# A change to a kernel

A Trainium2 kernel in raw Bass. Each change is traced through the code before it is run; then its result is given, and at the end why.

## The inputs

From the reference program:

~~~python
D_MODEL = 1024
BATCH = 1
SEQ = 512
DEPTH = 2
GRID_W = 64
CTX_LEN = 256
D_MIX = D_MODEL
BRANCH_W = D_MIX // 2
A_HEADS = 8
A_QK = BRANCH_W // (2 * A_HEADS)
A_V = 2 * A_QK
CONV_W = 3
C_HEADS = 8
C_HEAD_DIM = BRANCH_W // C_HEADS
NA_KH = 8
NA_KW = 16
D_GROUPS = 8
D_GROUP_W = BRANCH_W // D_GROUPS
Q_BLOCK = 128
ROPE_BASE = 10000.0
EPS = 1e-6
N_EVEN = (DEPTH + 1) // 2
N_ODD = DEPTH // 2
EVEN_IN = 8 * BRANCH_W
ODD_IN = 6 * BRANCH_W
DEPTH_2 = 1
SSD_HEADS = 8
SSD_HEAD_DIM = 64
SSD_D = SSD_HEADS * SSD_HEAD_DIM
SSD_GROUPS = 2
SSD_STATE = 128
SSD_CONV = 4
SSD_CHUNK = 128
SSD_CONV_DIM = SSD_D + 2 * SSD_GROUPS * SSD_STATE
SSD_COLS = SSD_D + SSD_CONV_DIM + SSD_HEADS
RWKV_HEADS = 8
RWKV_HEAD_DIM = 64
RWKV_D = RWKV_HEADS * RWKV_HEAD_DIM
DECAY_LORA = 64
AAA_LORA = 64
GATE_LORA = 128
RWKV_COLS = 3 * RWKV_D + DECAY_LORA + AAA_LORA + GATE_LORA
RWKV_GN_EPS = 64e-5
D_MIX_2 = SSD_D + RWKV_D
D_IN = SSD_COLS + RWKV_COLS
D_FF = 2816
FFN_CONV = 3
NORM_EPS = 1e-6
def setup_inputs(seed=0):
    out = dict(first_inputs(seed))
    for name, value in second_inputs(seed + 1).items():
        if name != "x":
            out[name + "_2"] = value
    return out
def setup_inputs(seed=0):
    import zlib
    import numpy as np
    out = dict(_drawn_inputs(seed))
    spreads = {}
    factors = {'lam_a': 8.0,
     'rpb_c': 6.343,
     'ssd_conv_b_2': 3.525,
     'ssd_d_2': 3.027,
     'rwkv_w2_2': 8.0,
     'rwkv_a0_2': 4.118,
     'rwkv_k_k_2': 3.667,
     'rwkv_k_a_2': 2.803,
     'rwkv_ln_w_2': 3.634,
     'rwkv_ln_b_2': 8.0,
     'ffn_conv_b_2': 3.793}
    for name, (base, spread) in spreads.items():
        noise = np.random.default_rng([zlib.crc32(name.encode()), seed]).standard_normal(out[name].shape)
        drawn = base * np.exp(spread * noise) if base else spread * noise
        out[name] = __import__('jax').numpy.asarray(drawn.astype(out[name].dtype))
    for name, factor in factors.items():
        out[name] = (out[name] * factor).astype(out[name].dtype)
    return out
~~~

## The kernel

This version passes the check below. Parts that the changes do not touch are left out, as marked.

~~~python
import math
from contextlib import ExitStack
import concourse.bass as bass
import numpy as np
from concourse import mybir
F32 = mybir.dt.float32
F32R = mybir.dt.float32r
ALU = mybir.AluOpType
ACT = mybir.ActivationFunctionType
AX = mybir.AxisListType
P = 128
D = 1024
KD = D // P
S = 512
# ... lines 15 to 20 left out
FT = BW // P
# ... lines 22 to 81 left out
class Ring:
    def __init__(self, env, name, source, chunks, parts, ahead=False):
        self.env, self.nc, self.source, self.chunks, self.parts = env, env.nc, source, chunks, parts
# ... lines 85 to 90 left out
    def prefetch(self, eng):
        for s in range(2):
            eng.dma_start(self.env.raw[s][:], self.source[s]).then_inc(self.env.raw_in[s], 16)
    def load(self, sp, c, s):
        sp.wait_ge(self.lo_done, c - 1)
        src = self.source[bass.ds(c, 1)].rearrange("a p k n -> (a p) k n")
# ... lines 97 to 104 left out
    def prefetch_next(self, sp, following):
        for s in range(2):
            sp.wait_ge(self.lo_done, self.chunks - (self.chunks - 1 - s) % 2)
            sp.dma_start(self.env.raw[s][:], following.source[s]).then_inc(self.env.raw_in[s], 16)
    def slot(self, c, s):
        return self.parts[s] if len(self.parts) == 2 else self.parts[c]
    def hi(self, act, i, s, freed=None):
        act.wait_ge(self.env.raw_in[s], self.base[s] + 16 + 16 * i)
        if freed is not None:
            act.wait_ge(*freed)
        self.nc.scalar.copy(self.slot(2 * i + s, s)[:, 0], self.env.raw[s][:]).then_inc(self.hi_done, 1)
# ... lines 116 to 150 left out
def stage_out(env, name, streams, mix, ring, wide, next_ring, lead, home_free, junk):
# ... lines 152 to 170 left out
    with nc.Block() as block:
        @block.sync
        def _(sp):
            for s in range(2):
                sp.wait_ge(ring.lo_done, ring.chunks - 1 + s)
                sp.dma_start(env.raw[s][:], next_ring.source[s]).then_inc(env.raw_in[s], 16)
# ... lines 177 to 183 left out
        def _(act):
# ... lines 185 to 207 left out
            def hi(i):
                act.wait_ge(affine_done, i + 1)
                nc.scalar.copy(part(0, i), back(i)).then_inc(hi_done, 1)
            split(0)
            split(1)
            ring.hi(act, 1, 0)
            split(2)
            ring.hi(act, 1, 1)
            for i in range(3, tiles):
                split(i)
            for i in range(0, tiles, 2):
                if i == tiles - 2:
                    for s in range(2):
                        next_ring.hi(act, 0, s, home_free and (product, home_free))
# ... lines 222 to 228 left out
                if i < tiles - 2:
                    hi(i)
                norm(i + 1)
                if i == tiles - 2:
                    hi(i)
                hi(i + 1)
# ... lines 235 to 264 left out
                pe.wait_ge(lo_done, lead_tokens // P)
                for k in range(KD):
                    if (n, k) == (0, FT):
                        turn(tiles - 2)
                    if (n, k) == (lead_chunks, 2):
                        turn(tiles - 1)
                    for i, (wp, tp) in enumerate(PASSES):
                        nc.tensor.matmul(
                            bank(env, n, lead_tokens), next_ring.parts[c][:, wp, k, f * P : (f + 1) * P], env.tok[:, tp, k, 0:lead_tokens],
                            start=k == 0 and i == 0, stop=k == KD - 1 and i == 2)
        @block.vector
        def _(dve):
            st = Steps(dve, step)
            def split(i):
                for g in range(2):
                    dve.wait_ge(mix_hi, 2 * i + g + 1)
                    hi = env.tok[:, 0, g * FT : (g + 1) * FT, cols(i)].bitcast(F32)
                    nc.vector.tensor_tensor(env.tok[:, 1, g * FT : (g + 1) * FT, cols(i)], mix[g][:, :, cols(i)], hi, ALU.subtract).then_inc(mix_lo, 1)
            def residual(i):
                x, t, _at, gate = jobs[i][0:4]
                r = ss[:, i, 1:2]
                dve.wait_ge(squared, done[i, 0])
                nc.vector.tensor_scalar(ss[:, i, 0:1], ss[:, i, 0:1], EPS, None, ALU.add).then_inc(based, 1)
                dve.wait_ge(root_ready, i + 1)
                st.link(nc.vector.reciprocal(r, r))
                nc.vector.scalar_tensor_tensor(out(i), out(i), r, gate, ALU.mult, ALU.mult).then_inc(gated, 1)
                dve.wait_ge(gated, i + 1)
                nc.vector.tensor_tensor(x[:, t, :], out(i), x[:, t, :], ALU.add).then_inc(added, 1)
            def invert(i):
                q = ss[:, i, 2:3]
                dve.wait_ge(reroot, i + 1)
                nc.vector.reciprocal(q, q).then_inc(inverse, 1)
            def affine(i):
                gain, shift = jobs[i][4:]
                dve.wait_ge(turned, i + 1)
                m = nc.vector.tensor_tensor(back(i), back(i), wide_column(gain), ALU.mult)
                if shift is not None:
                    st.link(m)
                    m = nc.vector.tensor_tensor(back(i), back(i), wide_column(shift), ALU.add)
                m.then_inc(affine_done, 1)
            def lo(i):
                dve.wait_ge(affine_done, i + 1)
                dve.wait_ge(hi_done, i + 1)
                nc.vector.tensor_tensor(part(1, i), back(i), part(0, i).bitcast(F32), ALU.subtract).then_inc(lo_done, 1)
            for i in range(tiles):
                split(i)
            for i in range(0, tiles, 2):
                residual(i)
                invert(i)
                residual(i + 1)
                affine(i)
                if i < tiles - 2:
                    lo(i)
                invert(i + 1)
                affine(i + 1)
                if i == tiles - 2:
                    lo(i)
                lo(i + 1)
E_Z, E_Q, E_K, E_GA, E_BG = range(5)
EVEN_CHUNKS = 10, 4
MOD_FIRST, MOD_LATE, MW = 8, 16, CW // 4
def mod_product(env, b, cond, slot):
    for k in range(KD):
        for j in range(4):
            m = env.nc.tensor.matmul(
                env.PS[32 * j : 32 * (j + 1), b * BANK : b * BANK + MW], cond[:, k, :], slot[:, k, j * MW : (j + 1) * MW],
                start=k == 0, stop=k == KD - 1)
    return m
def mod_columns(env, b, mod_row, chunks):
    halves = env.ident[:].rearrange("p (k x) -> p k x", x=2 * 32)
    for i, n in enumerate(chunks):
        for h in range(2):
            out = env.PS[h * MW : (h + 1) * MW, b * BANK + 4 * i : b * BANK + 4 * (i + 1)].rearrange("p (k r) -> p k r", r=2)
            m = env.nc.tensor.matmul(out, mod_row[:, n * MW : (n + 1) * MW], halves[:, :, 32 * h : 32 * h + 2], start=True, stop=True)
    return m
def mod_rows(env, b, mod_row, first, r):
    for i in range(2):
        out = bank(env, b + i).rearrange("p (c j x) -> p c j x", c=2, j=4)
        rows = mod_row[:, (first + 2 * i) * MW : (first + 2 * i + 2) * MW].rearrange("p (c x) -> p c x", x=MW)
        for j in range(4):
# ... lines 345 to 351 stand in the diff
        eng.dma_start(out[b : b + 8], source[b + 8 : b + 16]).then_inc(arrived, 16)
        eng.dma_start(out[b + 8 : b + 16], source[b : b + 8]).then_inc(arrived, 16)
def stage_even_front(env, ring, pT, vN, taps):
    nc, A = env.nc, env.A
    COPIED, MULTIPLIED = EVEN_CHUNKS
    SLOTS = 4
    TILES = 2 * (COPIED + MULTIPLIED)
    with ExitStack() as ctx:
        sem = lambda n: env.semaphore("front_" + n)
        sb = lambda n, shape: ctx.enter_context(nc.sbuf_tensor("front_" + n, shape, F32))
        cond, npre = sb("cond", [P, KD, 32]), sb("npre", [P, 2, KD, 2])
        lam, lam_t, lam_s, ss = sb("lam", [P, 4, A_QK]), sb("lam_t", [P, A_QK]), sb("lam_s", [P, 2]), sb("ss", [P, NT])
        slots = [nc.alloc_sbuf_tensor_at(f"front_w{s}", [P, KD, CW], F32, offset=env.tok_at + s * KD * CW * 4) for s in range(SLOTS)]
        flat = pT[:].rearrange("p n t -> p (n t)")
        xs = flat[:, 0 : NT * D].rearrange("p (t d) -> p t d", d=D)
        turned_x = flat[:, NT * D : 2 * NT * D].rearrange("p (k t) -> p k t", t=ST)
        xs_turned = flat[:, 0 : NT * D].rearrange("p (k t) -> p k t", t=ST)
        late = flat[:, 2 * NT * D : 2 * NT * D + KD * CW].rearrange("p (k n) -> p k n", n=CW)
        v_flat = vN[:].rearrange("p t c -> p (t c)")
# ... lines 371 to 376 stand in the diff
        w_in = [sem(f"w_mod_in{s}") for s in range(SLOTS)]
        mod_ready, mod_added, cols_ready, affine = sem("mod_ready"), sem("mod_added"), sem("cols_ready"), sem("affine")
        lam_dot, lam_exp, step = sem("lam_dot"), sem("lam_exp"), sem("step")
        squares, mean_ready, root_ready, scaled, turned, raw_even, raw_odd = (
            sem("squares"), sem("mean"), sem("root"), sem("scaled"), sem("turned"), sem("raw_even"), sem("raw_odd"))
        normed, hi_done, lo_pool, lo_dve = sem("normed"), sem("hi_done"), sem("lo_pool"), sem("lo_dve")
        late_in, late_ready, late_added, late_cols, late_affine, rows_ready, rows_read = (
            sem("late_in"), sem("late_ready"), sem("late_added"), sem("late_cols"), sem("late_affine"), sem("rows_ready"), sem("rows_read"))
        tile_ready, x_out, c_out, gate_done, v_ready, v_out = (
            sem("tile_ready"), sem("x_out"), sem("c_out"), sem("gate_done"), sem("v_ready"), sem("v_out"))
        SMALL = 16 * 7
        streams = [(env.X, TX, 0, 0), (env.CX, TC, TX, 1)]
        each = [(x, t, t0 + t) for x, n, t0, _r in streams for t in range(n)]
        order = (0, 4, 1, 5, 2, 3)
        jobs = [(s, k) for k in range(KD) for s in streams]
        x_bank, c_bank = lambda n: bank(env, n % 3), lambda n: bank(env, 3 + n % 2, L)
        vjobs = [(s, t) for s in range(2) for t in range(NT)]
        job_cols = lambda j: slice(jobs[j][0][2] * P, (jobs[j][0][2] + jobs[j][0][1]) * P)
        job_raw = lambda j: turned_x[:, jobs[j][1], job_cols(j)]
        job_norm = lambda j: xs_turned[:, jobs[j][1], job_cols(j)]
        on_pool = lambda j: (j // 2 + j % 2) % 2 == 0
        job_part = lambda j, part: env.tok[:, part, jobs[j][1], job_cols(j)]
        with nc.Block() as block:
            @block.sync
            def _(sp):
                def weights(c):
                    sp.dma_start(env.raw[c % 2][:], A["w_in_even"][c]).then_inc(env.raw_in[c % 2], 16)
                sp.dma_start(cond[:], A["cond"]).then_inc(cond_in, 16)
                sp.dma_start(env.X[:], A["x"].rearrange("(t p) d -> p t d", p=P)).then_inc(x_in, 16)
                sp.dma_start(env.CX[:], A["ctx"].rearrange("(t p) d -> p t d", p=P)).then_inc(c_in, 16)
                for s in range(SLOTS):
                    sp.dma_start(slots[s][:], A["w_mod"][s]).then_inc(w_in[s], 16)
                weights(0)
                for n in range(SLOTS, MOD_FIRST):
                    sp.wait_ge(mod_ready, n - SLOTS + 1)
                    sp.dma_start(slots[n % SLOTS][:], A["w_mod"][n]).then_inc(w_in[n % SLOTS], 16)
                weights(1)
                for n, l in enumerate((0, 0, 1)):
                    sp.dma_start(env.gate[n], A["norm_post"][l].partition_broadcast(P)).then_inc(gates_in, 16)
                for c in range(2, ring.chunks):
                    sp.wait_ge(ring.lo_done, c - 1)
                    weights(c)
                    for p in (2 * c - 4, 2 * c - 3):
                        if p < MOD_LATE:
# ... lines 421 to 435 stand in the diff
                    pool.wait_ge(hi_done, j + 1)
                    pool.wait_ge(normed, j + 1)
                    nc.gpsimd.tensor_tensor(job_part(j, 1), job_norm(j), job_part(j, 0).bitcast(F32), ALU.subtract).then_inc(lo_pool, 1)
                ring.lo(pool, 0, 0)
                for j in filter(on_pool, range(len(jobs))):
                    lo(j)
                for c in range(1, ring.chunks):
                    ring.lo(pool, c, c % 2)
            @block.tensor
            def _(pe):
                def turn(j):
                    (x, n, t0, _r), k = jobs[j]
                    if j >= 4:
                        pe.wait_ge(raw_odd if j % 2 else raw_even, (j - 4) // 2 + 1)
                    for t in range(n):
                        if k == 0:
                            pe.wait_ge(scaled, order.index(t0 + t) + 1)
                        m = nc.tensor.transpose(bank(env, 4 + j % 4, P, t * P), xs[:, t0 + t, k * P : (k + 1) * P], env.ident[:])
                    m.then_inc(turned, 1)
                pe.wait_ge(cond_ready, 1)
                for n in range(MOD_FIRST):
                    pe.wait_ge(w_in[n % SLOTS], 16 * (n // SLOTS + 1))
                    if n >= SLOTS:
                        pe.wait_ge(mod_added, n - SLOTS + 1)
                    mod_product(env, n % SLOTS, cond, slots[n % SLOTS]).then_inc(mod_ready, 1)
                    if n < SLOTS:
                        for j in range(4 * n, 4 * n + 4):
                            turn(j)
                pe.wait_ge(mod_added, MOD_FIRST)
                mod_columns(env, 0, mod_row, range(MOD_FIRST)).then_inc(cols_ready, 1)
                for n in range(TILES):
                    s, f = n // 2 % 2, n % 2
                    if f == 0:
                        pe.wait_ge(ring.lo_done, n // 2 + 1)
                    if n >= 3:
                        pe.wait_ge(x_out, n - 2)
                    if n >= 2:
                        pe.wait_ge(c_out, n - 1)
                    out, tokens = (x_bank(n), c_bank(n)), ((0, S), (S, ST))
                    if n == 0:
                        pe.wait_ge(affine, 2)
                        pe.wait_ge(raw_odd, KD)
                        pe.wait_ge(raw_even, KD)
                        for k in range(KD):
                            pe.wait_ge(lo_pool, k + 1)
                            pe.wait_ge(lo_dve, k + 1)
                            for i, (wp, tp) in enumerate(PASSES):
                                for o, (a, b) in zip(out, tokens):
                                    m = nc.tensor.matmul(
                                        o, ring.parts[0][:, wp, k, 0:P], env.tok[:, tp, k, a:b], start=k == 0 and i == 0, stop=k == KD - 1 and i == 2)
                        m.then_inc(tile_ready, 1)
                    else:
                        ring.transposed(s, f, out, tokens).then_inc(tile_ready, 1)
                    if n < MOD_LATE:
                        pe.wait_ge(late_in, 16 * (n + 1))
                        if n >= 2:
                            pe.wait_ge(late_added, n - 1)
                        mod_product(env, 5 + n % 2, cond, late).then_inc(late_ready, 1)
                    if n == MOD_LATE:
                        pe.wait_ge(late_added, MOD_LATE)
                        mod_columns(env, 7, mod_row, range(12, 20)).then_inc(late_cols, 1)
                    if n in (MOD_LATE, MOD_LATE + 2, MOD_LATE + 4):
                        g = (n - MOD_LATE) // 2
                        if g:
                            pe.wait_ge(rows_read, g)
                        mod_rows(env, 5, mod_row, (8, 8, 20)[g], (0, 1, 0)[g]).then_inc(rows_ready, 1)
                for n, (s, t) in enumerate(vjobs):
                    if t == 0:
                        pe.wait_ge(ring.lo_done, COPIED + MULTIPLIED + s + 1)
                    if n < 3:
                        pe.wait_ge(x_out, TILES + n - 2)
                    else:
                        pe.wait_ge(v_out, n - 2)
                    ring.natural(s, t, bank(env, (TILES + n) % 3, CW)).then_inc(v_ready, 1)
            @block.scalar
            def _(act):
                act.dma_start(env.ident[:], A["ident"]).then_inc(small_in, 16)
                act.dma_start(npre[:], A["norm_pre"]).then_inc(small_in, 16)
                act.dma_start(taps[:], A["conv_b"]).then_inc(small_in, 16)
                act.dma_start(env.pre2[:], A["pre_mix"]).then_inc(small_in, 16)
                act.dma_start(env.pre_ffn[:], A["pre_ffn"]).then_inc(small_in, 16)
                act.dma_start(lam[:], A["lam_a"].partition_broadcast(P)).then_inc(small_in, 16)
                act.dma_start(env.subln[:], A["subln"]).then_inc(small_in, 16)
                act.wait_ge(cleared, 1)
                for j in range(4):
                    act.dma_start(bmod[32 * j : 32 * j + 2], A["b_mod"][j]).then_inc(bias_in, 16)
                act.wait_ge(cond_in, 16)
                nc.scalar.activation(cond[:], cond[:], ACT.Silu).then_inc(cond_ready, 1)
                act.wait_ge(lam_dot, 2)
                nc.scalar.activation(lam_s[:], lam_s[:], ACT.Exp).then_inc(lam_exp, 1)
                act.wait_ge(x_in, 16)
                act.wait_ge(c_in, 16)
                for x, t, at in (each[i] for i in order[::2]):
                    nc.scalar.activation(xs[:, at, :], x[:, t, :], ACT.Square, accum_out=ss[:, at : at + 1]).then_inc(squares, 1)
                act.wait_ge(mean_ready, 1)
                nc.scalar.activation(ss[:], ss[:], ACT.Sqrt).then_inc(root_ready, 1)
                ring.hi(act, 0, 0)
                for j in range(0, len(jobs), 2):
                    act.wait_ge(turned, j + 1)
                    nc.scalar.copy(job_raw(j), bank(env, 4 + j % 4, jobs[j][0][1] * P)).then_inc(raw_even, 1)
                act.wait_ge(affine, 2)
                for j in range(len(jobs)):
                    act.wait_ge(raw_odd if j % 2 else raw_even, j // 2 + 1)
                    (_x, _n, _t, r), k = jobs[j]
                    nc.scalar.activation(
                        job_part(j, 0), job_raw(j), ACT.Identity, bias=env.shift[:, 0, k, r : r + 1], scale=env.gain[:, 0, k, r : r + 1]).then_inc(hi_done, 1)
                ring.hi(act, 0, 1)
                for n in range(2 * COPIED):
                    act.wait_ge(tile_ready, n + 1)
                    nc.scalar.copy(pT[:, n, S:ST], c_bank(n)).then_inc(c_out, 1)
                    if n % 2:
                        c = n // 2 + 2
                        ring.hi(act, c // 2, c % 2)
                act.wait_ge(x_out, 2 * COPIED)
                act.wait_ge(c_out, 2 * COPIED)
# ... lines 551 to 565 stand in the diff
                def added(n, b):
                    return nc.vector.tensor_tensor(
                        mod_row[:, n * MW : (n + 1) * MW], bank(env, b, MW), bmod[:, n * MW : (n + 1) * MW], ALU.add)
                def affines(l, b, done):
                    cols = bank(env, b, 4 * MOD_FIRST).rearrange("p (j k r) -> p j k r", j=2, k=KD)
                    nc.vector.scalar_tensor_tensor(env.gain[:, l], cols[:, 1], 1.0, npre[:, l], ALU.add, ALU.mult).then_inc(done, 1)
                    nc.vector.tensor_copy(env.shift[:, l], cols[:, 0]).then_inc(done, 1)
                nc.vector.memset(env.eps[:], EPS)
                nc.vector.memset(v_flat, 0.0).then_inc(cleared, 1)
                dve.wait_ge(cleared, 1)
                dve.wait_ge(small_in, SMALL)
                for j in range(2):
                    nc.vector.tensor_tensor_reduce(
                        lam_t[:], lam[:, 2 * j, :], lam[:, 2 * j + 1, :], 1.0, 0.0, ALU.mult, ALU.add, lam_s[:, j : j + 1]
                    ).then_inc(lam_dot, 1)
                    dve.wait_ge(lam_dot, j + 1)
                dve.wait_ge(lam_exp, 1)
                st.link(nc.vector.tensor_tensor(env.neg_lam[:], lam_s[:, 1:2], lam_s[:, 0:1], ALU.subtract))
                st.link(nc.vector.tensor_scalar(env.neg_lam[:], env.neg_lam[:], -LAM_INIT0, None, ALU.add))
                st.link(nc.vector.tensor_scalar(env.subln[:], env.subln[:], 1.0 - LAM_INIT0, None, ALU.mult))
                dve.wait_ge(x_in, 16)
                dve.wait_ge(c_in, 16)
                for x, t, at in (each[i] for i in order[1::2]):
                    st.inc(nc.vector.tensor_tensor_reduce(
                        xs[:, at, :], x[:, t, :], x[:, t, :], 1.0, 0.0, ALU.mult, ALU.add, ss[:, at : at + 1]))
                dve.wait_ge(step, st.n)
                dve.wait_ge(squares, NT // 2)
                nc.vector.tensor_scalar(ss[:], ss[:], 1.0 / D, EPS, ALU.mult, ALU.add).then_inc(mean_ready, 1)
                dve.wait_ge(root_ready, 1)
                st.link(nc.vector.reciprocal(ss[:], ss[:]))
                for x, t, at in (each[i] for i in order):
                    nc.vector.tensor_scalar(xs[:, at, :], x[:, t, :], ss[:, at : at + 1], None, ALU.mult).then_inc(scaled, 1)
                dve.wait_ge(bias_in, 16 * 4)
                for n in range(MOD_FIRST):
                    dve.wait_ge(mod_ready, n + 1)
                    added(n, n % SLOTS).then_inc(mod_added, 1)
                    if n < SLOTS:
                        for j in (4 * n + 1, 4 * n + 3):
                            dve.wait_ge(turned, j + 1)
                            nc.vector.tensor_copy(job_raw(j), bank(env, 4 + j % 4, jobs[j][0][1] * P)).then_inc(raw_odd, 1)
                dve.wait_ge(cols_ready, 1)
                affines(0, 0, affine)
                dve.wait_ge(affine, 2)
                def lo(j):
                    dve.wait_ge(hi_done, j + 1)
                    dve.wait_ge(normed, j + 1)
                    nc.vector.tensor_tensor(job_part(j, 1), job_norm(j), job_part(j, 0).bitcast(F32), ALU.subtract).then_inc(lo_dve, 1)
                for j, ((_x, n, t0, r), k) in enumerate(jobs):
                    dve.wait_ge(raw_odd if j % 2 else raw_even, j // 2 + 1)
                    nc.vector.tensor_scalar(
                        job_norm(j), job_raw(j), env.gain[:, 0, k, r : r + 1], env.shift[:, 0, k, r : r + 1], ALU.mult, ALU.add).then_inc(normed, 1)
                    if j >= 2 and not on_pool(j - 2):
                        lo(j - 2)
                for j in (len(jobs) - 2, len(jobs) - 1):
                    if not on_pool(j):
                        lo(j)
                def roped(m):
                    u, w = pT[:, E_Q * FT + m, 0:S], swapped[m % 2]
                    dve.wait_ge(tables_in, 16)
                    dve.wait_ge(swap_in[m % 2], 16 * SWAP_PIECES * (m // 2 + 1))
                    st.inc(nc.vector.tensor_tensor(w, w, tables[:, 1], ALU.mult))
                    st.link(nc.vector.tensor_tensor(u, u, tables[:, 0], ALU.mult))
                    nc.vector.tensor_tensor(u, u, w, ALU.add).then_inc(rope_done, 1)
                def convolved(f):
                    z = pT[:, E_Z * FT + f, :]
                    steps = Steps(dve, conv_step, 5 * f)
                    dve.wait_ge(based, f + 1)
                    for a, b in ((0, S), (S, ST)):
                        m = nc.vector.scalar_tensor_tensor(conv[:, a + 1 : b], z[:, a : b - 1], taps[:, f, 0:1], conv[:, a + 1 : b], ALU.mult, ALU.add)
                        steps.inc(m)
                    dve.wait_ge(conv_step, steps.base + steps.n)
                    for a, b in ((0, S), (S, ST)):
                        m = nc.vector.scalar_tensor_tensor(conv[:, a : b - 1], z[:, a + 1 : b], taps[:, f, 2:3], conv[:, a : b - 1], ALU.mult, ALU.add)
                        steps.inc(m)
                    dve.wait_ge(conv_step, steps.base + steps.n)
                    steps.inc(nc.vector.tensor_tensor(z, conv, pT[:, E_BG * FT + f, :], ALU.mult))
                for n in range(TILES):
                    dve.wait_ge(tile_ready, n + 1)
                    if n < 2 * COPIED:
                        nc.vector.tensor_copy(pT[:, n, 0:S], x_bank(n)).then_inc(x_out, 1)
                    else:
                        tile = (E_Z if n - 2 * COPIED < FT else E_BG) * FT + (n - 2 * COPIED) % FT
                        if n == 2 * COPIED:
                            dve.wait_ge(gate_done, 1)
                        nc.vector.tensor_tensor(pT[:, tile, 0:S], x_bank(n), pT[:, tile, 0:S], ALU.mult).then_inc(x_out, 1)
                        nc.vector.tensor_tensor(pT[:, tile, S:ST], c_bank(n), pT[:, tile, S:ST], ALU.mult).then_inc(c_out, 1)
                    if n < MOD_LATE:
                        dve.wait_ge(late_ready, n + 1)
                        added(MOD_FIRST + n, 5 + n % 2).then_inc(late_added, 1)
                    if n == MOD_LATE:
                        dve.wait_ge(late_cols, 1)
                        affines(1, 7, late_affine)
                    if n in (MOD_LATE, MOD_LATE + 2, MOD_LATE + 4):
                        g = (n - MOD_LATE) // 2
# ... lines 660 to 670 stand in the diff
                        dve.wait_ge(conv_step, 5 * FT)
                    dve.wait_ge(v_ready, n + 1)
                    nc.vector.tensor_copy(vN[:, t, s * CW : (s + 1) * CW], bank(env, (TILES + n) % 3, CW)).then_inc(v_out, 1)
def load_even_head(eng, head, qk, stack, arrived):
    g, r = head // (P // A_QK), head % (P // A_QK)
    rows = slice(r * A_QK, (r + 1) * A_QK)
    transfers = [(0, slice(0, 2), 0), (3, slice(0, 2), 1)]
    transfers += [(z, slice(j, j + 1), (z // 2, z % 2)[j]) for z in (1, 2) for j in range(2)]
    for z, js, part in transfers:
        source = qk[rows, part].rearrange("p (j m g) t -> p j m g t", j=2, m=2)[:, js, :, g, :]
        eng.dma_start(stack[head % 2][z * A_QK : (z + 1) * A_QK, js].bitcast(F32), source.bitcast(F32)).then_inc(arrived[head % 2], 16)
def stage_split(env, pT, qk, stack):
    nc = env.nc
    with ExitStack() as ctx:
        sem = lambda name: env.semaphore("qk_" + name)
        hi_done, lo_done = sem("hi_done"), sem("lo_done")
        order = [j * FT + m * 2 + g for g in range(2) for j in range(2) for m in range(2)]
        with nc.Block() as block:
            @block.sync
            def _(sp):
                sp.wait_ge(lo_done, FT)
                for head in range(2):
                    load_even_head(sp, head, qk, stack, env.even_stacked)
            @block.scalar
            def _(act):
                for n in order:
                    scale = A_QK**-0.5 if n < FT else 1.0
                    nc.scalar.activation(qk[:, 0, n, :], pT[:, E_Q * FT + n, :], ACT.Copy, scale=scale).then_inc(hi_done, 1)
            @block.vector
            def _(dve):
                for i, n in enumerate(order):
                    scale = A_QK**-0.5 if n < FT else 1.0
                    dve.wait_ge(hi_done, i + 1)
                    nc.vector.scalar_tensor_tensor(
                        qk[:, 1, n, :], pT[:, E_Q * FT + n, :], scale, qk[:, 0, n, :].bitcast(F32), ALU.mult, ALU.subtract).then_inc(lo_done, 1)
def stage_diff_attention(env, pT, qk, vN, stack, O, ring):
    nc = env.nc
    GROUP = P // A_QK
    GROUPS = A_HEADS // GROUP
    UNITS = GROUP * NT
    with ExitStack() as ctx:
        sem = lambda name: env.semaphore("da_" + name)
        sb = lambda name, shape: ctx.enter_context(nc.sbuf_tensor("da_" + name, shape, F32))
        neg_max, sums, recip, ratio = sb("neg_max", [P, 2]), sb("sums", [P, 2, 2]), sb("recip", [P, 8, 2]), sb("ratio", [P, 1])
        ex = [[pT[:, E_Q * FT + 2 * b + m, :] for m in range(2)] for b in range(2)]
        at = [pT[:, E_K * FT + b, :] for b in range(2)]
        atT = [pT[:, E_K * FT + 2 + b, :] for b in range(2)]
        stacked, scores_ready = env.even_stacked, [sem(f"scores{m}") for m in range(2)]
        max_ready, exp_done, combined, turned = [sem(f"max{m}") for m in range(2)], [sem(f"exp{m}") for m in range(2)], sem("combined"), sem("turned")
        turned_out, pv_ready, o_out, dve_step = sem("turned_out"), sem("pv"), sem("o_out"), sem("step")
        T0, O0 = 4 * BANK, 6 * BANK
        def unit(u):
            hh, qt = u // NT, u % NT
            return hh, qt, (ST if qt < TX else L), (list(range(NT)) if qt < TX else list(range(TX, NT)))
        with nc.Block() as block:
            @block.sync
            def _(sp):
                ring.prefetch(sp)
                for head in range(2, A_HEADS):
                    sp.wait_ge(scores_ready[1], NT * (head + 1))
                    load_even_head(sp, head, qk, stack, stacked)
            @block.tensor
            def _(pe):
                for m in range(2):
                    pe.sem_inc(scores_ready[m], 2 * NT)
                pe.sem_inc(turned, 2)
                pe.sem_inc(pv_ready, 2)
                with pe.Fori(0, GROUPS) as i:
                    n0 = UNITS * i
                    def scores(u):
                        hh, qt, n, _ = unit(u)
                        if qt == 0:
                            pe.wait_ge(stacked[hh % 2], 16 * 6 * (GROUP // 2) * i + 16 * 6 * (hh // 2 + 1))
                        for m in range(2):
                            q, k = stack[hh % 2][:, 0, m, qt * P : (qt + 1) * P], stack[hh % 2][:, 1, m, :]
                            pe.wait_ge(exp_done[m], n0 + u + 1)
                            if n == ST:
                                nc.tensor.matmul(bank(env, 2 * m), q, k[:, 0:S], start=True, stop=True)
                                r = nc.tensor.matmul(bank(env, 2 * m + 1, L), q, k[:, S:ST], start=True, stop=True)
                            else:
# ... lines 751 to 849 left out
def stage_diff_post(env, pT, O, ring):
    nc = env.nc
    G = NT * A_HEADS
    with ExitStack() as ctx:
# ... lines 854 to 860 left out
        with nc.Block() as block:
# ... lines 862 to 870 left out
            def _(dve):
# ... lines 872 to 879 left out
                for f in range(FT):
                    for n, (a, b) in enumerate(((0, S), (S, ST))):
                        dve.wait_ge(turned, 2 * f + n + 1)
                        nc.vector.scalar_tensor_tensor(
                            pT[:, E_Q * FT + f, a:b], bank(env, (2 * f + n) % 8, b - a), env.subln[:], pT[:, E_GA * FT + f, a:b], ALU.mult, ALU.mult
                        ).then_inc(mixed, 1)
            @block.scalar
            def _(act):
                for s in range(2):
                    ring.hi(act, 0, s)
# ... lines 890 to 899 left out
def layer_even(env):
    nc, A = env.nc, env.A
    with ExitStack() as layer:
# ... lines 903 to 905 left out
        pT, vN = sb(layer, "pT", [P, 5 * FT, ST]), sb(layer, "v", [P, NT, BW])
        flat = pT[:].rearrange("p n t -> p (n t)")
        ring = Ring(env, "even", A["w_in_even"], sum(EVEN_CHUNKS) + 2, env.operands("even", ST), ahead=True)
# ... lines 909 to 921 left out
        mix = [pT[:, g * FT : (g + 1) * FT, :] for g in (E_Q, E_Z)]
        env.ring = Ring(env, "odd", A["w_in_odd"], sum(ODD_CHUNKS) + 4, env.chunk_parts("odd"), ahead=True)
# ... lines 924 to 929 left out
def stage_odd_proj(env, ring, pT, kT, vN, uN, tables):
    nc = env.nc
    ONLY_X, KEYS = ODD_CHUNKS
    with ExitStack() as ctx:
        sem = lambda name: env.semaphore("odd_" + name)
        tile_ready, x_out, c_out, n_ready, n_out = sem("tile_ready"), sem("x_out"), sem("c_out"), sem("natural_ready"), sem("natural_out")
        tables_in = sem("tables_in")
# ... lines 937 to 939 left out
        with nc.Block() as block:
            @block.sync
            def _(sp):
                ring.load_rest(sp)
                sp.wait_ge(n_ready, 2 * NT + TX)
                for tensor, source in tables:
                    sp.dma_start(tensor, source).then_inc(tables_in, 16)
                sp.wait_ge(tables_in, 16 * len(tables))
# ... lines 948 to 951 left out
            def _(pe):
                def tile(s, f, n, free, out, tokens):
# ... lines 954 to 957 left out
                    ring.transposed(s, f, out, tokens).then_inc(tile_ready, 1)
                pe.sem_inc(tile_ready, 2)
                for j in (2, 3):
                    tile(j // 2, j % 2, j, None, (x_bank(j),), ((0, S),))
                with pe.Fori(1, ONLY_X // 2) as i:
                    for j in range(4):
# ... lines 964 to 966 left out
                        ring.transposed(j // 2, j % 2, (x_bank(j),), ((0, S),)).then_inc(tile_ready, 1)
# ... lines 968 to 979 left out
            def _(act):
                with act.Fori(0, (ONLY_X + KEYS) // 2) as i:
                    for s in range(2):
                        ring.hi(act, i + 1, s, (tile_ready, 4 * i + 2 * s + 2))
                for j in range(2 * KEYS):
                    act.wait_ge(tile_ready, 2 * ONLY_X + j + 1)
                    nc.scalar.copy(kT[:, j, S:ST], c_bank(j)).then_inc(c_out, 1)
                for s in range(2):
                    ring.hi(act, (ONLY_X + KEYS) // 2 + 1, s, (n_ready, NT * (s + 1)))
            @block.vector
            def _(dve):
                with dve.Fori(0, ONLY_X // 2) as i:
                    for j in range(4):
                        dve.wait_ge(tile_ready, 4 * i + j + 1)
                        out = pT[:, bass.ds(4 * i + j, 1), :].rearrange("p a t -> p (a t)")
                        nc.vector.tensor_copy(out, x_bank(j)).then_inc(x_out, 1)
                for j in range(2 * KEYS):
                    dve.wait_ge(tile_ready, 2 * ONLY_X + j + 1)
# ... lines 998 to 1010 left out
def stage_fourier(env, pT, kT, uN, parts, stacks, bias, dft_t, dft_f, mid, ring):
    nc, A = env.nc, env.A
    q_parts, k_parts = parts
    with ExitStack() as ctx:
# ... lines 1015 to 1019 left out
        with nc.Block() as block:
# ... lines 1021 to 1030 left out
            def _(act):
                act.wait_ge(scaled, 1)
                for n, (part, x, f) in enumerate(splits):
                    nc.scalar.copy(part[:, 0, f, :], x).then_inc(hi_done, 1)
                    if n == FT:
                        ring.hi(act, 0, 0)
# ... lines 1037 to 1039 left out
                ring.hi(act, 0, 1)
# ... lines 1041 to 1080 left out
    nc, A = env.nc, env.A
# ... lines 1082 to 1237 left out
    nc, A = env.nc, env.A
    with ExitStack() as layer:
        sb = lambda name, shape: layer.enter_context(nc.sbuf_tensor("odd_" + name, shape, F32))
        pT = sb("pT", [P, 3 * FT, S])
# ... lines 1242 to 1258 left out
        ring = Ring(env, "out1", A["w_out"][1], D // CW, chunks, ahead=True)
# ... lines 1260 to 1265 left out
        env.ring = Ring(env, "sec", A["w_in_2"], sum(SECOND_CHUNKS), env.chunk_parts("sec2"), ahead=True)
# ... lines 1267 to 1273 left out
def stage_second_proj(env, ring, pT, zN, dtN, loads):
    nc, A = env.nc, env.A
    TURNED, NATURAL = SECOND_CHUNKS
    LOOPS = TURNED // 2
    with ExitStack() as ctx:
        sem = lambda name: env.semaphore("sec_" + name)
        tile_ready, x_out, dt_ready, z_ready, z_out = sem("tile_ready"), sem("x_out"), sem("dt_ready"), sem("z_ready"), sem("z_out")
# ... lines 1281 to 1285 left out
        with nc.Block() as block:
            @block.sync
            def _(sp):
                sp.dma_start(w_dt[:], A["w_dt"]).then_inc(w_dt_in, 16)
                for c in range(2, ring.chunks):
                    ring.load(sp, c, c % 2)
                    for tensor, source in loads[3 * (c - 2) : 3 * (c - 1)]:
                        sp.dma_start(tensor, source).then_inc(consts_in, 16)
# ... lines 1294 to 1300 left out
            def _(pe):
                def chunk(s, c, free):
                    pe.wait_ge(ring.lo_done, c + 1)
                    for f in range(2):
                        pe.wait_ge(x_out, free + f)
                        ring.transposed(s, f, (bank(env, 2 * s + f),), ((0, S),)).then_inc(tile_ready, 1)
                for s in range(2):
                    for f in range(2):
                        ring.transposed(s, f, (bank(env, 2 * s + f, S - LEAD, LEAD),), ((LEAD, S),)).then_inc(tile_ready, 1)
# ... lines 1310 to 1335 left out
            def _(act):
                with act.Fori(0, LOOPS) as i:
                    for s in range(2):
                        ring.hi(act, i + 1, s, (tile_ready, 4 * i + 2 * s + 2))
                ring.hi(act, LOOPS + 1, 0, (tile_ready, 2 * TURNED))
# ... lines 1341 to 1350 left out
            def _(dve):
                with dve.Fori(0, LOOPS) as i:
                    for j in range(4):
                        dve.wait_ge(tile_ready, 4 * i + j + 1)
                        out = pT[:, bass.ds(4 * i + j, 1), :].rearrange("p a t -> p (a t)")
                        nc.vector.tensor_copy(out, bank(env, j)).then_inc(x_out, 1)
                for n in range(4 * LOOPS, 2 * TURNED):
                    dve.wait_ge(tile_ready, n + 1)
# ... lines 1359 to 1772 left out
def stage_rwkv_core(env, pT, W, G, y, ring):
    nc, C2 = env.nc, env.C2
    PAIRS = 2 * TX
    with ExitStack() as ctx:
# ... lines 1777 to 1800 left out
        with nc.Block() as block:
            @block.tensor
            def _(pe):
# ... lines 1804 to 1817 left out
                def blocks(b, at, stationary, moving):
# ... lines 1819 to 1824 left out
                def one(b, lv):
                    pe.wait_ge(cut[b], lv + 1)
                    pe.wait_ge(x_out[b], lv)
                    blocks(b, 4 * b, nT(b, lv), home(G_X, b)).then_inc(first[b], 1)
                def two(b, lv):
                    pe.wait_ge(t1_out[b], lv)
                    pe.wait_ge(xt_out[b], lv)
                    if lv < LEVELS - 1:
                        blocks(b, 4 * b, xt(b), t1(b)).then_inc(second[b], 1)
                    blocks(b, 4 * b + 2, t1(b), xt(b)).then_inc(third[b], 1)
# ... lines 1835 to 1933 left out
            def _(act):
# ... lines 1935 to 1956 left out
                for s in range(2):
                    ring.hi(act, 0, s)
# ... lines 1959 to 2070 left out
def stage_ffn_up(env, ring, down_ring, fT, yb, taps, conv_b):
    nc, A = env.nc, env.A
    with ExitStack() as ctx:
# ... lines 2074 to 2079 left out
        with nc.Block() as block:
# ... lines 2081 to 2105 left out
            def _(act):
                def pair(n, s, i, more):
                    act.wait_ge(ready, n + 1)
                    if more:
                        ring.hi(act, i + 1, s)
                    else:
                        down_ring.hi(act, 0, s)
# ... lines 2113 to 2150 left out
def stage_ffn_down(env, ring, fT, gate, Y):
    nc, A = env.nc, env.A
    with ExitStack() as ctx:
# ... lines 2154 to 2160 left out
        with nc.Block() as block:
# ... lines 2162 to 2183 left out
            def _(act):
                with act.Fori(1, LOOPS) as i:
                    for s in range(2):
                        ring.hi(act, i, s, (multiplied, 2 * i + s - 1))
                ring.hi(act, LOOPS, 0, (multiplied, 2 * LOOPS - 1))
# ... lines 2189 to 2214 left out
def layer_second(env):
    nc, A = env.nc, env.A
    with ExitStack() as block2:
        top = nc.sbuf_base
        with ExitStack() as mixers:
# ... lines 2220 to 2222 left out
            pT = sb("pT", [P, 22, S])
# ... lines 2224 to 2232 left out
            row = lambda name, source: source.partition_broadcast(P) if name in ROWS2 else source
# ... lines 2234 to 2265 left out
    env.nc, env.A = nc, A
# ... lines 2267 to 2379 left out
def host_arrays(I):
# ... lines 2381 to 2399 left out
    a["rope"] = rope_constants()
# ... lines 2401 to 2413 left out
    A = {k[3:]: nc.dram_tensor(k, v.shape, mybir.dt.from_np(v.dtype), kind="ExternalInput").ap() for k, v in arrays.items()}
# ... lines 2415 to 2418 left out
~~~

## The check

Each version is built for the chip and then run in the instruction-level simulator with its race detector on. The run must end, and the outputs must be finite and agree with the reference within bounds. A version can fail by a data race, a semaphore race, a deadlock, NaN or inf, wrong values, a read of memory that it has not written, or a refusal by the build. The simulator fills memory that was never written with NaN and refuses most reads of bytes that still belong to an earlier tile. The race detector takes semaphore waits and drains, with what follows from them, as order. Queue order serves between TensorE's matmuls and transposes, except in the row-tile case below; on another engine it does not order a compute instruction's write after an earlier compute instruction's read, whatever the distance. It also counts as data races, when nothing orders them, two engines on one PSUM bank and 32-partition quadrant, reads included; two matmuls from different row tiles of one tiling mode into one bank and quadrant; and two Pool instructions in which different Q7 cores both read or both write the same 16 partitions, the cores being counted from each operand's start partition. A wait on an engine's compute instruction covers its earlier compute instructions. Most reads of SBUF or PSUM bytes last written under another tensor's name are refused, padding included.

## Change 1, to the kernel above

~~~diff
--- before.py
+++ after.py
@@ -345,7 +345,6 @@
             pick = env.ident[:, 32 * j + r : 32 * j + r + 1].to_broadcast([P, P])
             m = env.nc.tensor.matmul(out[:, :, j], pick, rows, start=True, stop=True)
     return m
-SWAPS_FROM = 12
 SWAP_PIECES = P // 8
 def swap(eng, out, source, arrived):
     for b in range(0, P, 16):
@@ -371,6 +370,7 @@
         mod_row, bmod = v_flat[:, 0 : 24 * MW], v_flat[:, 24 * MW : 48 * MW]
         tables = v_flat[:, 24 * MW : 24 * MW + 2 * S].rearrange("p (x t) -> p x t", x=2)
         swapped, conv = [v_flat[:, 48 * MW - S : 48 * MW], v_flat[:, 0:S]], v_flat[:, S : S + ST]
+        blocks = lambda v: [v[b * 16 + h * 8 : b * 16 + (h + 1) * 8] for b in range(P // 16) for h in range(2)]
         tables_in, swap_in, rope_done, based, conv_step = sem("tables_in"), [sem("swap0"), sem("swap1")], sem("rope_done"), sem("based"), sem("conv_step")
         gates_in, bias_in, cleared = sem("gates_in"), sem("bias_in"), sem("cleared")
         cond_in, cond_ready, small_in, x_in, c_in = sem("cond_in"), sem("cond_ready"), sem("small_in"), sem("x_in"), sem("c_in")
@@ -421,15 +421,6 @@
                             if p:
                                 sp.wait_ge(late_ready, p)
                             sp.dma_start(late, A["w_mod"][MOD_FIRST + p]).then_inc(late_in, 16)
-                    if c == SWAPS_FROM:
-                        sp.wait_ge(rows_read, 3)
-                        sp.dma_start(tables, A["rope"]).then_inc(tables_in, 16)
-                    if c >= SWAPS_FROM:
-                        for m in (2 * (c - SWAPS_FROM), 2 * (c - SWAPS_FROM) + 1):
-                            if m >= 2:
-                                sp.wait_ge(rope_done, m - 1)
-                            source = pT[:, E_Q * FT + m, 0:S]
-                            swap(sp, swapped[m % 2], source, swap_in[m % 2])
             @block.gpsimd
             def _(pool):
                 def lo(j):
@@ -551,15 +542,20 @@
                 for g in (E_BG, E_GA):
                     view = pT[:, g * FT : (g + 1) * FT, :]
                     nc.scalar.activation(view, view, ACT.Silu).then_inc(gate_done, 1)
+                act.wait_ge(rows_read, 3)
+                act.dma_start(tables, A["rope"]).then_inc(tables_in, 16)
                 for c in range(COPIED, COPIED + MULTIPLIED):
-                    ring.hi(act, c // 2 + 1, c % 2, (tile_ready, 2 * c + 2))
-                    if c >= COPIED + 2:
-                        for f in (2 * (c - COPIED - 2), 2 * (c - COPIED - 2) + 1):
-                            act.wait_ge(c_out, 2 * (COPIED + 2) + f + 1)
-                            act.wait_ge(rows_read, 3)
+                    for m in (2 * (c - COPIED), 2 * (c - COPIED) + 1):
+                        if m >= 2:
+                            act.wait_ge(rope_done, m - 1)
+                        swap(act, swapped[m % 2], pT[:, E_Q * FT + m, 0:S], swap_in[m % 2])
+                        f = m - FT + 1
+                        if 0 <= f < FT:
+                            act.wait_ge(c_out, 2 * COPIED + f + 1)
                             if f:
                                 act.wait_ge(conv_step, 5 * f)
                             nc.scalar.activation(conv, pT[:, E_Z * FT + f, :], ACT.Copy, scale=taps[:, f, 1:2]).then_inc(based, 1)
+                    ring.hi(act, c // 2 + 1, c % 2, (tile_ready, 2 * c + 2))
             @block.vector
             def _(dve):
                 st = Steps(dve, step)
@@ -660,11 +656,12 @@
                         dve.wait_ge(gates_in, 16 * 3)
                         dve.wait_ge(rows_ready, g + 1)
                         nc.vector.tensor_tensor(env.gate[g], env.PS[:, 5 * BANK : 7 * BANK], env.gate[g], ALU.mult).then_inc(rows_read, 1)
-                    if 2 * COPIED < n:
-                        roped(n - 2 * COPIED - 1)
+                    if n >= 2 * COPIED + 2:
+                        roped(n - 2 * COPIED - 2)
                     if n >= 2 * COPIED + FT:
                         convolved(n - 2 * COPIED - FT)
-                roped(2 * FT - 1)
+                for m in (2 * FT - 2, 2 * FT - 1):
+                    roped(m)
                 for n, (s, t) in enumerate(vjobs):
                     if n == 0:
                         dve.wait_ge(rope_done, 2 * FT)
~~~

### Trace

1. Hunks in order.
 - The constant `SWAPS_FROM` goes.
 - A lambda `blocks` over slices is added in `stage_even_front`. No printed line calls it.
 - The sync queue loses `rows_read` wait, tables DMA (`tables_in`) and eight `swap` calls (`swap_in`, `rope_done`).
 - The scalar queue gains those, interleaved with the `conv` copies (`based`, `c_out`, `conv_step`), and `ring.hi` moves to the end of each trip.
 - The vector engine ropes from n = 22 instead of 21, with two `roped` calls after the loop.

2. Constants. D is 1024, BRANCH_W 512, so FT = 4, NT = 6. TILES = 28, `2 * COPIED` = 20, the ring has 16 chunks. Two 128-row tiles per chunk give CW = 256, MW = 64. `v_flat` has 6 * 512 = 3072 columns: `mod_row` 0..1536, `bmod` 1536..3072, `tables` 1536..2560, `swapped[0]` 2560..3072, `swapped[1]` 0..512, `conv` 512..1280. The new overlays are mutually disjoint, but all lie on `mod_row` or `bmod`.

3. Can `blocks` or the lost constant break the build? The lambda body is never evaluated. Every printed use of `SWAPS_FROM` is removed in the diff; lines left out elsewhere are not shown, and nothing printed hints at another use.

4. May the scalar queue overwrite `mod_row` and `bmod`? `act.wait_ge(rows_read, 3)` precedes the tables DMA and all swaps. The third `rows_read` comes from the vector engine at n = 20, after `dve.wait_ge(rows_ready, g + 1)` with g = 2, the last `mod_rows` on TensorE. The last `mod_columns` precedes it on TensorE. `bmod` is last read by `added` at n = 15, earlier on the vector engine, which had itself waited `bias_in`. The wait therefore covers old reads, old DMAs and the memset.

5. Does that wait stall anything needed for n = 20? Scalar has by then done `hi` for chunks 0..11: in the first loop n = 19 gives c = 11. Tile 20 uses chunk 10, `x_out` 18, `c_out` 19, and scalar's gate Silu (`gate_done`) stands before the wait. `mod_rows` for g = 2 waits `rows_read` 2, from n = 18. The third count arrives.

6. Sources of the swaps. `pT[:, E_Q * FT + m, 0:S]` is tile 4 + m, tiles 4..11, copied by the vector engine at n = 4..11. Scalar passed `x_out` 20 before the Silus, so these bytes are written. Does the rope overwrite a source during the read? `roped(m)` waits `swap_in[m % 2]` for 16 * 16 * (m // 2 + 1). `swap` issues 16 DMAs of 16 each, 256 in all, so the full count is awaited, as the Trainium skill's DMA page demands for landed data.

7. Destinations and shared semaphores. m = 2 writes `swapped[0]` after `rope_done` 1, which is the last instruction of `roped(0)` and the last reader of `w`. m = 3 waits 2, m = 7 waits 6, i.e. `roped(5)`. Because `roped(m-2)` itself waited the full `swap_in` count, two generations never share the semaphore in flight.

8. Scalar trips by hand against the vector engine.
 - c = 10: swaps 0 and 1 with no wait; `hi` chunk 12 after `tile_ready` 22.
 - c = 11: m = 2 waits `rope_done` 1; m = 3 waits 2, f = 0 waits `c_out` 21, `based` 1; `hi` chunk 13 after `tile_ready` 24.
 - c = 12: m = 4 waits 3, f = 1 waits `c_out` 22 and `conv_step` 5, `based` 2; m = 5 waits 4, f = 2 waits `conv_step` 10, `based` 3; `hi` chunk 14 after 26.
 - c = 13: m = 6 waits 5, f = 3 waits `conv_step` 15, `based` 4; m = 7 waits 6, f = 4 is skipped; `hi` chunk 15 after 28.

9. Is there a cycle? Vector n = 22 and 23 need chunk 11 (already split) and swaps 0, 1: `rope_done` reaches 2. Tile 24 needs chunk 12, whose `hi` asked only `tile_ready` 22. At n = 24 `roped(2)` needs swap 2, released by `rope_done` 1; `convolved(0)` needs `based` 1, which needs `rope_done` 2 and `c_out` 21 from n = 20. At n = 25 `convolved(1)` needs `based` 2: `tile_ready` 24, `rope_done` 3, `conv_step` 5, all from n = 24 or before.
 At n = 26 the tile needs chunk 13, split before swap 4; `roped(4)` and `convolved(2)` need `rope_done` 4 and `conv_step` 10, from n = 25. At n = 27 `convolved(3)` needs `based` 4: `tile_ready` 26, `rope_done` 5, `conv_step` 15, all from n = 26 or before. After the loop `roped(6)` finds swap 6 issued, and swap 7 asks `rope_done` 6 from n = 27. Then `hi` 15 asks `tile_ready` 28. No trip depends on its own successor.

10. The banks on TensorE: tile n waits `x_out` n - 2 and `c_out` n - 1, both incremented before the vector engine's rope in the same trip, so a stalled rope only delays later tiles.

11. The `conv` copy reads Z tile f whole. Columns S..ST are signalled by `c_out` 21 + f; columns 0..S are written by the instruction before it on the same engine, covered by that wait. Could `c_out` be met by scalar's own counts? Scalar waited its 20 counts earlier, and vector n = 20 starts its multiply only after `gate_done`. Rewriting `conv` for f waits 5f steps, and `convolved(f)` has five `steps.inc`: all its reads are done.

12. Inside the vector engine, `convolved(f)` reads BG tile f, written in the same trip n = 24 + f. Its `conv_step` waits fall on instructions issued after that write, so the write is covered. With the later `roped` index no operand changes, and `tables_in` 16 is awaited on every call. `Steps` itself is left out of the print.

13. `ring.hi` moved: it keeps `(tile_ready, 2 * c + 2)`, which means chunk c has left slot c % 2, and chunk c + 2 takes it. `raw_in` counts are unchanged; `weights(c)` on sync still waits `lo_done` c - 1 and no longer stops behind swaps.

14. Reuse of `v_flat` by `vN`: vector n = 0 of vjobs waits `rope_done` 8 and `conv_step` 20. Each swap was awaited by its rope and each `conv` write by `convolved`, so the `vN` writes follow everything. The new DMAs are SBUF to SBUF or DRAM to SBUF from scalar, plain same-dtype copies, which the Trainium skill's DMA page assigns to SP or ACT.

15. Weighing: the riskiest new access is swap 1 at c = 10 over `mod_row`, closed by `act.wait_ge(rows_read, 3)`; the riskiest order is `hi` behind the swaps, closed by the hand run in steps 8 and 9. No fault was found; the forecast is that the version passes, with the left-out `Steps` and `Ring` lines as the residual doubt.

Verdict before the run: it passes the check (chance of passing: 90 in 100).

### Result

The version passed the check. It also gave the right result on a Trainium2 chip.

## Why change 1 passed

A near version deadlocked:

~~~text
DeadlockException: Deadlock detected!
simulate(): machine quiescent with 49 timeline(s) still parked — deadlock:
  core 0 I-193: parked on SemWait { wait: SyncWait { sync_type: semaphore, id: 107, ant_name: Some("even_weights_hi"), wait_mode: sem_ge_imm, wait_value: Some(15), wait_reg: None }, receive_overhead_ns: 35 }
  core 0 I-2515: parked on SemWait { wait: SyncWait { sync_type: semaphore, id: 154, ant_name: Some("front_c_out"), wait_mode: sem_ge_imm, wait_value: Some(26), wait_reg: None }, receive_overhead_ns: 29 }
~~~

From that version to this one:

~~~diff
--- before.py
+++ after.py
@@ -550,11 +550,11 @@
                             act.wait_ge(rope_done, m - 1)
                         swap(act, swapped[m % 2], pT[:, E_Q * FT + m, 0:S], swap_in[m % 2])
-                    ring.hi(act, c // 2 + 1, c % 2, (tile_ready, 2 * c + 2))
-                    if c >= COPIED + 2:
-                        for f in (2 * (c - COPIED - 2), 2 * (c - COPIED - 2) + 1):
-                            act.wait_ge(c_out, 2 * (COPIED + 2) + f + 1)
+                        f = m - FT + 1
+                        if 0 <= f < FT:
+                            act.wait_ge(c_out, 2 * COPIED + f + 1)
                             if f:
                                 act.wait_ge(conv_step, 5 * f)
                             nc.scalar.activation(conv, pT[:, E_Z * FT + f, :], ACT.Copy, scale=taps[:, f, 1:2]).then_inc(based, 1)
+                    ring.hi(act, c // 2 + 1, c % 2, (tile_ready, 2 * c + 2))
             @block.vector
             def _(dve):
~~~

The easiest break is the in-order scalar queue, where each `swap` from m = 2 on waits for a rope and each `conv` copy is needed by the vector engine before it can rope further. What keeps it right is `f = m - FT + 1`, which puts the copy for f = 0 in trip c = 11, after swap 3, before swap 5's `act.wait_ge(rope_done, m - 1)` asks for 4.

The near version tied the copies to `if c >= COPIED + 2:`, so that the first stands after both swaps and `ring.hi` of trip c = 12. There swap 5 waits for `rope_done` 4, which comes from `roped(3)` at n = 25. The vector engine is at n = 24, where `convolved(0)` waits for `based` 1, queued behind swap 5.

The message fits. `even_weights_hi` never reaches 15, so chunk 14 was never split; its `tile_ready` 26 was already met, and scalar likely stands at swap 5. The `front_c_out` wait for 26 is likely TensorE at tile 27: that count comes from n = 25, which the vector engine never reaches. The message does not name the scalar and vector waits. The deciding rule, in-order queues with no circular wait, follows from the code's waits.

The trace in hindsight. The forecast was right. Step 9 decided it: it follows `based` 1 to `rope_done` 2 and `c_out` 21, and each later count to an earlier trip; recounted, all hold. Steps 12 and 13 rested partly on the left-out `Steps` and `Ring` lines, and step 3 on unseen uses of `SWAPS_FROM`; step 15 named the first two as residual doubt. The simulator pass settles these for the simulator, and the correct result on a Trainium2 chip bears out the order there.

To carry over. When DMAs and copies that wait on another engine move onto one in-order queue, list for each wait what the awaited engine must receive first from that queue, directly or through other engines, and check that this item stands earlier on the same queue.
